# A change to a kernel

A Trainium2 kernel in Tile. Each change is traced through the code before it is run; then its result is given, and at the end why.

## The inputs

From the reference program:

~~~python
D_MODEL = 1024
BATCH = 1
SEQ = 1024
DEPTH = 1
D_FF = 2816
HEAD_DIM = 64
NSA_HEADS = 8
NSA_KV_GROUPS = 2
NSA_HPG = NSA_HEADS // NSA_KV_GROUPS
CMP_BLOCK = 32
CMP_STRIDE = 16
CMP_HIDDEN = 256
SEL_BLOCK = 64
SEL_TOP_N = 16
SEL_Q_BLOCK = 64
WINDOW = 512
WIN_Q_BLOCK = 128
FOX_HEADS = 8
FOX_Q_BLOCK = 128
MEM_LEN = 256
MEM_HEADS = 4
MEM_HEAD_DIM = D_MODEL // MEM_HEADS
NUM_BUCKETS = 32
MAX_DISTANCE = 128
RMS_EPS = 1e-6
NEG_INF = -1e30
FORCE_BONUS = 1e4
NSA_Q = NSA_HEADS * HEAD_DIM
NSA_KV = NSA_KV_GROUPS * HEAD_DIM
FOX_W = FOX_HEADS * HEAD_DIM
IN_SPLITS = (NSA_Q, NSA_KV, NSA_KV, NSA_KV, NSA_KV, NSA_KV, NSA_KV, 3 * NSA_HEADS,
             FOX_W, FOX_W, FOX_W, FOX_HEADS, D_MODEL, D_MODEL)
IN_WIDTH = NSA_Q + 6 * NSA_KV + 3 * NSA_HEADS + 3 * FOX_W + FOX_HEADS + 2 * D_MODEL
kernel_name = 'hybrid_nsa_fox_macaron'
~~~

The reference program's inputs, by name, type and shape:

~~~text
x: float32 [1, 1024, 1024]
mem: float32 [1, 256, 1024]
rel_bias_table: float32 [32, 8]
ffn1_norm: float32 [1, 1024]
ffn1_w_gate: float32 [1, 1024, 2816]
ffn1_w_up: float32 [1, 1024, 2816]
ffn1_w_down: float32 [1, 2816, 1024]
mix_norm: float32 [1, 1024]
mix_w_in: float32 [1, 1024, 4896]
mix_b_forget: float32 [1, 8]
cmp_pos_k: float32 [1, 32, 64]
cmp_pos_v: float32 [1, 32, 64]
cmp_k_w1: float32 [1, 2048, 256]
cmp_k_w2: float32 [1, 256, 64]
cmp_v_w1: float32 [1, 2048, 256]
cmp_v_w2: float32 [1, 256, 64]
w_up_nsa: float32 [1, 512, 1024]
w_up_fox: float32 [1, 512, 1024]
mix_w_out: float32 [1, 1024, 1024]
mem_q_norm: float32 [1, 1024]
mem_kv_norm: float32 [1, 1024]
mem_w_q: float32 [1, 1024, 1024]
mem_w_kv: float32 [1, 1024, 2048]
mem_w_o: float32 [1, 1024, 1024]
ffn2_norm: float32 [1, 1024]
ffn2_w_gate: float32 [1, 1024, 2816]
ffn2_w_up: float32 [1, 1024, 2816]
ffn2_w_down: float32 [1, 2816, 1024]
final_norm: float32 [1024]
~~~

## The kernel

This version passes the check below. Parts that the changes do not touch are left out, as marked.

~~~python
import math
from contextlib import ExitStack
import numpy as np
import concourse.bass as bass
import concourse.tile as tile
from concourse import mybir
from concourse.masks import make_identity
F32 = mybir.dt.float32
F32R = mybir.dt.float32r
BF16 = mybir.dt.bfloat16
AF = mybir.ActivationFunctionType
ALU = mybir.AluOpType
# ... lines 13 to 15 left out
P = 128
S = 1024
D = 1024
NT = S // P
KC = D // P
# ... lines 21 to 37 left out
    def col(key, w, c0, n=P):
# ... lines 39 to 56 left out
    for j, (k0, k1) in enumerate(((0, 3), (3, 6), (6, 8))):
# ... lines 58 to 94 left out
def _arrays(inputs):
# ... lines 96 to 109 left out
    return {k: np.ascontiguousarray(v) for k, v in arrays.items()}, index
# ... lines 111 to 120 stand in the diff
        self.on, self.run, self.after, self.uses = on, run, after, uses
        self.rank, self.delay, self.table = rank, delay, table
        self.heirs, self.missing = [], len(after)
        self.engine = self.start = self.end = None
        for a in after:
            a.heirs.append(self)
        for u in uses:
            u.users += 1
class Plan:
# ... lines 130 to 137 stand in the diff
        acc = [(x, False) for x in reads] + [(x, True) for x in writes]
        acc = [(x if isinstance(x, tuple) else (x, None), w) for x, w in acc]
        for (b, key), w in acc:
            for k, o, ww in b.log:
# ... lines 142 to 147 left out
                uses[id(b)] = b
# ... lines 149 to 155 stand in the diff
    @staticmethod
    def lag(a, b):
        if a == b:
            return {"DVE": 128.0, "ACT": 142.0}.get(a, 0.0)
        return 200.0 if a == "PE" else 235.0 if b == "PE" else 75.0 if a == "POOL" else 170.0 if b == "POOL" else 135.0
    def room(self, o, far):
        t, n = 0.0, {}
        for u in o.uses:
            if not u.open:
                pool, cap = self.caps[u.tag]
                for key, free in ((pool, self.pools[pool]), ("." + u.tag, cap)):
# ... lines 167 to 173 stand in the diff
        free = dict.fromkeys(("PE", "ACT", "DVE", "POOL", "SP"), 0.0)
        table = None
        ready = [o for o in self.ops if not o.missing]
        by_rank, low, done = sorted(self.ops, key=lambda o: o.rank), 0, []
        while len(done) < len(self.ops):
# ... lines 179 to 196 left out
            if o.table and o.table != table:
                table, cost = o.table, cost + 1300.0
            o.start, o.engine, o.end = t, e, t + cost + o.delay
            free[e] = t + cost
            for u in o.uses:
# ... lines 202 to 214 stand in the diff
            for h in o.heirs:
                h.missing -= 1
                if not h.missing:
                    ready.append(h)
        self.total = max(o.end for o in done)
# ... lines 220 to 241 stand in the diff
        return [self.t[hf][s][k // 2]()[:, (k % 2) * 512 + a:(k % 2) * 512 + b] for s in range(2)]
class Forms:
    SUMS = {1: ((0, 0), (1, 1), 1), 2: ((0, 0),), 3: ((0, 1), (1, 1), -1), 4: ((1, 0), (0, 0), -1), 5: ((1, 1),),
# ... lines 245 to 251 stand in the diff
        return [self.t[i][s][k // 2]()[:, (k % 2) * 512:(k % 2) * 512 + 512] for s in range(2)]
class Block:
    def __init__(self, ctx, tc, io, index):
# ... lines 255 to 271 left out
        self.pools = {n: pool(n, k, **({"space": PSUM} if n == "ps" else {})) for n, k in POOLS.items()}
        self.plan = Plan(POOLS, TAGS)
        self.r, self.rate = 0.0, 1.0
        self.turn = Buf(None, None)
# ... lines 276 to 288 stand in the diff
    def act(self, n, run, reads, writes, count=1, sbuf=False, acc=False, table=None, rank=None, hold=()):
        ns = 0.833 * n + 53 * count + sbuf * 40 + 93 * acc
        self.plan.op({"ACT": ns}, lambda _: run(), reads, writes, self.r if rank is None else rank, table=table,
                     hold=hold)
    def dve(self, ns, run, reads, writes, rank=None, delay=0.0):
        self.plan.op({"DVE": ns}, lambda _: run(), reads, writes, self.r if rank is None else rank, delay)
    def pool(self, ns, run, reads, writes, rank=None):
        self.plan.op({"POOL": ns}, lambda _: run(), reads, writes, self.r if rank is None else rank)
    def dma(self, nbytes, run, reads, writes, rank=None):
        self.plan.op({"SP": max(60.0, nbytes / 350.0)}, lambda _: run(), reads, writes,
                     self.r if rank is None else rank, 2000.0)
    def mm3(self, out, a, b, first, last, more=False):
        mm = self.nc.tensor.matmul
        mm(out, a[0], b[0], start=first, stop=False, skip_group_check=more)
        mm(out, a[0], b[1], start=False, stop=False, skip_group_check=more)
        mm(out, a[1], b[0], start=False, stop=last, skip_group_check=more)
# ... lines 305 to 307 left out
    def split(self, n, src, hi, lo, reads, wh, wl, scale=None, count=1, rank=None, sbuf=False):
        nc = self.nc
        def f():
            for s, h in zip(src(), hi()):
                if scale is None:
                    nc.scalar.copy(h, s)
                else:
                    nc.scalar.activation(h, s, AF.Copy, scale=scale)
        def g():
            for s, h, l in zip(src(), hi(), lo()):
                if scale is None:
                    nc.vector.tensor_sub(l, s, h.bitcast(F32))
                else:
                    nc.vector.scalar_tensor_tensor(l, s, scale, h.bitcast(F32), op0=ALU.mult, op1=ALU.subtract)
        self.act(n, f, reads, wh, count=count, rank=rank, sbuf=sbuf, hold=[b[0] if isinstance(b, tuple) else b for b in wl])
        self.dve(1.04 * n + 70 * count, g, list(reads) + list(wh), wl, rank=rank)
    def weight(self, key, lead=14.0):
        nc = self.nc
        raw, hi, lo = self.buf("wr"), self.buf("w", F32R), self.buf("w", F32R)
# ... lines 327 to 331 left out
    def gain(self, name, lead=20.0):
# ... lines 333 to 341 left out
        key = lambda j: j if parts > 1 else None
# ... lines 343 to 370 left out
        hf, off = t // 4, (t % 4) * P
        put = lambda s, k: H.t[hf][s][k // 2]().rearrange("p (k t) -> p k t", k=2)[:, :, off:off + P]
        self.norm_T(x, g, put, lambda s, j: H.t[hf][s][2 * j:2 * j + 2], t % 4)
    def proj(self, key, hT, evac, lead=14.0):
        w = self.weight(key, lead)
        for hf in range(2):
            ps = self.buf("mm")
# ... lines 378 to 384 stand in the diff
    def sum_on(self, n, out, a, b, sign, reads, writes, rank=None):
        nc = self.nc
        op = ALU.add if sign > 0 else ALU.subtract
        self.dve(1.04 * n + 70, lambda: nc.vector.tensor_tensor(out(), a(), b(), op=op), reads, writes, rank)
    def left_sums(self, key0, key1, lead=12.0):
        nc = self.nc
        raw = [self.buf("wa") for _ in range(2)]
        for b, key in zip(raw, (key0, key1)):
# ... lines 393 to 396 left out
        def make(i):
            parts, rank = self.LEFT[i], self.r - lead
            w, src = self.buf("wf", F32R), [raw[ij[0]] for ij in parts[:2]]
            if len(parts) == 1:
                val, rd = lambda: quarter(parts[0]), src
            else:
                t = self.buf("ws")
                self.sum_on(512, t, lambda: quarter(parts[0]), lambda: quarter(parts[1]), parts[2], src, [t], rank)
                val, rd = t, [t]
            self.act(512, lambda: nc.scalar.copy(w()[:, 0:512], val()), rd, [(w, 0)], sbuf=True, rank=rank + 3)
            self.dve(603, lambda: nc.vector.tensor_sub(w()[:, 512:1024], val(), w()[:, 0:512].bitcast(F32)),
                     rd + [(w, 0)], [(w, 1)], rank=rank + 3)
            return w
        return make
    def seven(self, key0, key1, F, use, apart=False):
        nc = self.nc
        make = self.left_sums(key0, None if apart else key1)
        x, y, z = (self.buf("z") for _ in range(3))
        vt = self.buf("vt")
        v, d = lambda: vt()[:, 0:512], lambda: vt()[:, 512:1024]
        def product(i, bank, first):
            w = make(i)
            for k in range(4):
# ... lines 420 to 439 stand in the diff
        use(1, 1, d, [(vt, 1)])
        product(7, z, False)
        self.dve(603, lambda: sub(v, z), [z], [(vt, 0)])
        use(0, 0, v, [(vt, 0)])
    def norm_forms(self, x, g, F, t):
        nc, off, half = self.nc, (t % 4) * P, t // 4
        xn = self.buf("xn")
        self.rms(x, g, xn, slack=1000.0)
        raw = F.raw[t] = self.buf("R" if half else "xs")
        for j in range(2):
# ... lines 450 to 453 left out
            self.pe(436, tr, [xn], [ps])
# ... lines 455 to 460 stand in the diff
            src = [(F.raw[4 * ij[1] + t % 4], ij[0]) for ij in parts[:2]]
# ... lines 462 to 467 left out
            put = lambda s, i=i: [F.t[i][s][a]().rearrange("p (k t) -> p k t", k=2)[:, :, off:off + P] for a in range(2)]
# ... lines 469 to 474 stand in the diff
        def parts(c):
            sg = [self.buf("sg") for _ in range(2)]
            at = lambda i, j, sg=sg: sg[i]()[:, j * 512:j * 512 + 512]
            def gate(i, j, view, reads, sg=sg, at=at):
                self.act(512, lambda: nc.scalar.activation(at(i, j), view(), AF.Silu), reads, [(sg[i], j)], table="silu")
# ... lines 480 to 483 left out
            for i, parts in self.LEFT.items():
# ... lines 485 to 493 left out
                self.dma(262144, lambda i=i, c=c, val=val: nc.sync.dma_start(gd[i]()[c], val()), rd, [(gd[i], c)])
# ... lines 495 to 503 stand in the diff
                s = early[c][j] if c < AHEAD else next(rows[c])
                for _ in s:
                    pass
            next(rows[c])
        return gd
    def ffn_down(self, n, gd, x, done):
        nc, H = self.nc, NFF // 2
        R = {i: v for i, v in Forms.SUMS.items()}
# ... lines 512 to 516 left out
        def load(i, k, m, lead=10.0):
# ... lines 518 to 534 left out
            for b, tag in ((raw, "gf"), (src[0], "df")):
# ... lines 536 to 540 left out
                made.append(hl)
            return made
        def stage(i, bank, first, evac):
            def one(k, q, t, g, w):
# ... lines 545 to 551 stand in the diff
                if k < H - 3:
# ... lines 553 to 582 left out
    def memory_kv(self, lead):
# ... lines 584 to 586 left out
        mT = [[self.buf("mT", F32R) for _ in range(2)] for _ in range(2)]
# ... lines 588 to 596 left out
        at = lambda k, a, b: [mT[s][k // 4]()[:, (k % 4) * 256 + a:(k % 4) * 256 + b] for s in range(2)]
        def keys(c):
            w, ps, kt = self.weight(("mk", c)), self.buf("mm"), self.buf("cc", F32R)
            for j in range(2):
# ... lines 601 to 607 stand in the diff
        def values(ch):
            mT = [[self.buf("mT", F32R) for _ in range(2)] for _ in range(2)]
            for s, j in ((s, j) for j in range(2) for s in range(2)):
                self.dma(524288, lambda s=s, j=j: nc.sync.dma_start(mT[s][j]().bitcast(F32), md[s][j]()), [md[s][j]], [mT[s][j]],
# ... lines 612 to 614 left out
            for j in range(4):
                w = self.weight(("mv", ch, j))
                for t in range(2):
                    def run(j=j, t=t, w=w):
                        for q in range(2):
# ... lines 620 to 626 stand in the diff
                for s in range(2):
                    self.dma(262144, lambda s=s, t=t, vt=vt: nc.sync.dma_start(self.vd[ch][t]()[:, s, :], vt[s]().bitcast(F32)),
                             [vt[s]], [(self.vd[ch][t], s)])
        return [lambda c=c: keys(c) for c in range(8)] + [lambda ch=ch: values(ch) for ch in range(2)]
    def compress(self, hT):
# ... lines 632 to 636 left out
        blocks = []
        self.compressed = kcc, vcs
        for which in "kv":
            kc = [self.buf("kc") for _ in range(2)]
            def clear(kc=kc):
# ... lines 642 to 661 stand in the diff
            pos, w2r = self.buf("cs"), self.buf("cs")
            w2 = self.buf("cs", F32R)
            self.dma(8192, lambda wi=wi, pos=pos: nc.sync.dma_start(pos()[:, 0:16], io["pos"][wi]), [], [pos], self.r - 20)
# ... lines 665 to 683 left out
            for j in range(4):
                w1 = self.weight(("c" + which, j))
                def run(j=j, w1=w1, fl=fl, ph=ph):
                    for q in range(4):
# ... lines 688 to 694 stand in the diff
            def cube(v=v, u=u):
                nc.vector.tensor_mul(u(), v(), v())
                nc.vector.tensor_scalar(u(), u(), 0.044715, 1.0, op0=ALU.mult, op1=ALU.add)
# ... lines 698 to 715 left out
                def run(po=po, wv=wv, hv=hv):
                    for q in range(2):
                        self.mm3(po()[0:64, 0:P], wv(q), hv(q, 0, P), q == 0, q == 1)
# ... lines 719 to 727 left out
                    def run(g=g, po=po, wv=wv, hv=hv):
                        for q in range(2):
                            self.mm3(po()[0:64, 0:64], hv(q, 64 * g, 64 * g + 64), wv(q), q == 0, q == 1)
# ... lines 731 to 742 left out
        ps = self.buf("mm")
# ... lines 744 to 750 left out
    def small_columns(self, hT, V):
        nc = self.nc
        self.gate = self.keep([P, NT, 24], "gate")
        area = self.buf("area")
        gf = lambda: area()[:, 0:NT * 32].rearrange("p (t n) -> p t n", n=32)
        ws = [self.weight(("sv", j)) for j in range(3)]
        for t in range(NT):
            ps = self.buf("mm")
            off = (t % 4) * P
            for j, (k0, k1) in enumerate(((0, 3), (3, 6), (6, 8))):
                def run(t=t, k0=k0, k1=k1, off=off, ps=ps):
# ... lines 762 to 768 stand in the diff
                       [ps], vb, vb, count=4)
            self.act(32, lambda t=t, ps=ps: nc.scalar.copy(gf()[:, t, :], ps()[:, 2 * P:VW]), [ps], [(area, t)])
        gate = self.gate
# ... lines 772 to 808 left out
        ps, pt = self.buf("mm"), self.buf("mm")
        flat = lambda t: t.rearrange("p h b -> p (h b)")
# ... lines 811 to 819 left out
    def proj_q(self, key, hT, Q, hi_at, **k):
        def evac(hf, ps):
            sl = slice(hf * 512, hf * 512 + 512)
            for e in range(2):
                h0 = hi_at[e]
                self.split(512, lambda e=e: [ps()[64 * e:64 * e + 64, :]], lambda e=e, h0=h0: [Q[e]()[h0:h0 + 64, sl]],
                           lambda e=e, h0=h0: [Q[e]()[64 - h0:128 - h0, sl]], [ps], [(Q[e], hf)], [(Q[e], hf)], scale=-0.125)
        self.proj(key, hT, evac, **k)
# ... lines 828 to 849 left out
        def evac(hf, ps):
            vt, pt = self.buf("t"), self.buf("mm")
            self.act(512, lambda: nc.scalar.copy(vt(), ps()), [ps], [vt])
            def tr():
                for q in range(4):
                    self.tr(pt()[:, q * P:(q + 1) * P], vt()[:, q * P:(q + 1) * P])
            self.pe(436, tr, [vt], [pt])
            for e in range(2):
                v = lambda s, e=e: [V[e]()[:, hf * 512:hf * 512 + 512].rearrange("p (t n) -> p t n", n=P)[:, :, 64 * s:64 * s + 64]]
                self.split(256, lambda e=e: [pt().rearrange("p (q h d) -> p q h d", h=2, d=64)[:, :, e, :]],
                           lambda v=v: v(0), lambda v=v: v(1), [pt], [(V[e], hf)], [(V[e], hf)])
# ... lines 861 to 864 left out
        def evac(hf, ps):
            t = self.buf("t")
            self.act(512, lambda: nc.scalar.activation(t(), ps(), AF.Tanh, scale=0.5), [ps], [t], table="exp")
            self.dma(262144, lambda: nc.sync.dma_start(self.gd[name][c]()[:, hf * 512:hf * 512 + 512], t()),
                     [t], [(self.gd[name][c], hf)])
        self.proj(key, hT, evac, **k)
    def group(self, kind, i, nb, r, Q, K1, K2, V, bias, out, unit, last=True, k0=0, mask=None, cmp=None, gate=None):
        nc = self.nc
        mm = nc.tensor.matmul
        rank = self.r
        pe = lambda ns, run, reads, writes: self.plan.op({"PE": ns}, lambda _: run(), reads, writes, rank)
        keys = lambda bs, b: [(x, h) for x in bs for h in range((b + 3) // 4)]
        p, m, l = [self.buf("p") for _ in range(2)], [self.buf("sm") for _ in range(2)], self.buf("sm")
        total = 0.0
        row = [nb[e] * P for e in range(2)]
        z = lambda e: p[e]()[:, 896:960]
        for e in range(2):
# ... lines 882 to 887 left out
            for j, (b, w) in enumerate(pieces):
                end = j == len(pieces) - 1
                st = self.buf("s")
                def scores(e=e, b=b, w=w, end=end, st=st):
                    q = Q[e]()[:, i[e] * P:(i[e] + 1) * P]
                    c = max(2, w) * P
                    ks = slice((k0 + b) * P, (k0 + b) * P + c)
                    mm(st()[:, 0:c], q, K1()[:, ks], start=True, stop=False)
# ... lines 896 to 902 stand in the diff
                    def masked(w=w, st=st):
# ... lines 904 to 917 left out
            def exps(e=e, j=len(pieces) - 1):
                nc.scalar.activation(p[e]()[:, 0:row[e]], p[e]()[:, 0:row[e]], AF.Exp, bias=m[e]()[:, j:j + 1], scale=-1.0,
                                     accum_out=l()[:, e:e + 1])
                if cmp:
                    nc.scalar.activation(z(e), z(e), AF.Exp, bias=m[e]()[:, 2:3], scale=-1.0, accum_out=l()[:, 2 + e:3 + e])
# ... lines 923 to 931 stand in the diff
                    nc.scalar.activation(p[e]()[:, 0:row[e]], p[e]()[:, 0:row[e]], AF.Copy, scale=l()[:, e:e + 1])
# ... lines 933 to 944 left out
        pv = unit["pv"]
        for j, (b0, n) in enumerate(banks):
# ... lines 947 to 957 left out
            def prod(b0=b0, n=n, j=j, hi=hi, lo=lo, blocks=blocks):
                for b in range(n):
                    v = cmp[2]() if blocks else V()[:, (k0 + b0 + b) * P:(k0 + b0 + b + 1) * P]
                    stop = last and j == len(banks) - 1 and b == n - 1
# ... lines 962 to 969 stand in the diff
                for j in range(2):
                    nc.scalar.copy(t()[0:64, j * 256:j * 256 + 256], pv()[64 * j:64 * j + 64, 0:256])
# ... lines 972 to 981 left out
    def ttr_min(self, out, a, b, init, acc):
        self.nc.vector.tensor_tensor_reduce(out=out, in0=a, in1=b, op0=ALU.add, op1=ALU.min,
                                            scale=1.0, scalar=init, accum_out=acc)
# ... lines 985 to 991 stand in the diff
        nc = self.nc
        gates = self.gates
        u = lambda tag, n=2: [self.buf(tag, F32R) for _ in range(n)]
        self.oc = []
        def gate(n):
            keys = [gates.pop(0) for _ in range(min(n, len(gates)))]
            return [lambda k=k: self.proj_gate(k, hT) for k in keys]
# ... lines 999 to 1009 left out
        for c in range(4):
            r0 = self.r
            bias, be = [self.buf("b") for _ in range(2)], self.buf("be")
# ... lines 1013 to 1025 stand in the diff
                com = dict(kind="nsa", i=(i, i), r=64 * g, Q=Q, unit=unit, bias=bias, out=(oc, i))
                self.group(nb=(i + 1, i + 1), K1=K[0][0][g], K2=K[0][1][g], V=V[0][g], last=False,
                           gate=lambda i=i, h=h: self.gate()[:, i, 8 + h:10 + h], **com)
# ... lines 1029 to 1036 left out
        for j in range(4):
            r0, cur, work = self.r, fox, []
            if j < 3:
                fox, work = fox_set(j + 1)
# ... lines 1041 to 1048 stand in the diff
                self.dma(524288, lambda j=j, e=e, cb=cb: nc.sync.dma_start(cb(), self.cd()[2 * j + e:2 * j + e + 1, :].to_broadcast([P, S])),
                         [self.cd], [cb], self.r - 6)
# ... lines 1051 to 1073 left out
        nc, src = self.nc, self.oc[c]
# ... lines 1075 to 1082 left out
    def up(self, name, gname, c, o, w, put):
# ... lines 1084 to 1086 left out
        for hf in range(2):
            sl = slice(hf * 512, hf * 512 + 512)
            ps = self.buf("mm")
            for k in range(4):
# ... lines 1091 to 1097 stand in the diff
            more()
# ... lines 1099 to 1116 left out
                def put(hf, c=c):
                    v, va, sl = self.buf("v"), self.va[c], slice(hf * 512, hf * 512 + 512)
                    def more():
                        self.pool(1200, lambda: nc.gpsimd.tensor_add(v(), v(), va()[:, sl]), [(va, hf)], [v])
                        self.split(512, lambda: [v()], lambda: [y.at(hf, c)[0]], lambda: [y.at(hf, c)[1]], [v],
                                   [(y.t[hf][0][c // 2], c % 2)], [(y.t[hf][1][c // 2], c % 2)], scale=0.5)
                    return v, [v], more
                self.up("ub", "gb", c, o, w, put)
        return y
    def out_proj(self, name, y, x, done, halves=(range(NT),)):
        nc = self.nc
        for ts, ch in ((ts, ch) for ts in halves for ch in range(2)):
            ws = [self.weight((name, ch, j), 16.0 - 4 * j) for j in range(4)]
            for t in ts:
                po, hf, off = self.buf("acc"), t // 4, (t % 4) * P
                for k in range(KC):
# ... lines 1133 to 1139 stand in the diff
                self.dve(602, add, [po], [(x[t], ch)])
                if ch == 1:
                    done(t)
    def cross(self, hT):
        nc = self.nc
        qs = [[self.buf("q", F32R) for _ in range(2)] for _ in range(8)]
        raw = [[self.buf("or") for _ in range(4)] for _ in range(2)]
        def project(c):
            def evac(hf, ps):
                sl = slice(hf * 512, hf * 512 + 512)
                self.split(512, lambda: [ps()], lambda: [qs[c][0]()[:, sl]], lambda: [qs[c][1]()[:, sl]],
                           [ps], [(qs[c][0], hf)], [(qs[c][1], hf)], scale=-0.0625)
            self.proj(("mq", c), hT, evac)
        def head(h):
# ... lines 1154 to 1161 left out
            for hf in range(2):
                pts = [self.buf("T") for _ in range(2)]
                for q in range(4):
                    tok = slice((4 * hf + q) * P, (4 * hf + q + 1) * P)
                    ps, p, st = self.buf("s"), self.buf("px"), self.buf("sm")
                    def scores(ps=ps, tok=tok):
# ... lines 1168 to 1174 stand in the diff
                        p()[:, 0:256], ps()[:, 0:256], AF.Exp, bias=st()[:, 0:1], scale=-1.0, accum_out=st()[:, 1:2]),
                        [ps], [p, st], acc=True, table="exp")
                    self.dve(85, lambda st=st: nc.vector.reciprocal(st()[:, 2:3], st()[:, 1:2]), [], [st])
# ... lines 1178 to 1193 left out
                for j in range(2):
                    po = self.buf("mm")
                    for b in range(2):
# ... lines 1197 to 1203 stand in the diff
                    self.plan.op({"ACT": 480, "DVE": 602}, out, [po], [(o, j)], self.r)
        r = self.r
        for c in range(2):
            project(c)
# ... lines 1208 to 1215 stand in the diff
        for hf in range(2):
            for h in range(4):
                self.split(1024, lambda hf=hf, h=h: [raw[hf][h]()], lambda hf=hf, h=h: [o.t[hf][0][h]()],
                           lambda hf=hf, h=h: [o.t[hf][1][h]()], [raw[hf][h]], [o.t[hf][0][h]], [o.t[hf][1][h]])
        return o
    def run(self):
        nc, io = self.nc, self.io
        xd = [self.dram([P, D], f"xd{t}") for t in range(NT)]
        self.gd = {n: [self.dram([P, S], f"{n}{c}") for c in range(8)] for n in ("ga", "gb")}
        late = [4, 5, 6, 7, 0, 1, 2, 3]
        def load(src, reads=None, order=range(NT), lead=16.0, step=1.0):
# ... lines 1227 to 1231 left out
        def then(x, name, store, H, norm):
            g = self.gain(name)
            def done(t):
                if store:
                    self.dma(524288, lambda: nc.sync.dma_start(xd[t](), x[t]()), [x[t]], [xd[t]])
                norm(x[t], g, H, t)
            return H, done
        self.r = -20.0
        keys = self.memory_kv(0.0)
        values = [keys.pop(), keys.pop()][::-1]
# ... lines 1242 to 1247 left out
        F = Forms(self, "F")
# ... lines 1249 to 1254 left out
        self.load_x = lambda order: load(lambda t: io["x"][t], order=order)
# ... lines 1256 to 1275 stand in the diff
        y = self.combine_b()
        x = load(lambda t: xd[t](), xd)
        hT3, done = then(x, "mem_q_norm", True, Halves(self, "h"), self.norm_into)
# ... lines 1279 to 1281 left out
        F, done = then(x, "ffn2_norm", True, Forms(self, "F"), self.norm_forms)
        self.out_proj("mo", o, x, done, (late,))
        gd = self.ffn_up("2", F)
# ... lines 1285 to 1288 left out
        def final(t):
# ... lines 1290 to 1292 left out
            for j in range(parts):
                self.dma(P * n * 4, lambda j=j: nc.sync.dma_start(io["out"][t][:, j * n:(j + 1) * n], out()[:, j * n:(j + 1) * n]),
                         [(out, j if parts > 1 else None)], [])
        self.load_x = lambda order: load(lambda t: xd[t](), xd, order=order)
# ... lines 1297 to 1304 stand in the diff
    io = {}
    for name, a in arrays.items():
        io[name] = nc.dram_tensor(f"in_{name}_dram", a.shape, mybir.dt.from_np(a.dtype), kind="ExternalInput").ap()
    io["out"] = nc.dram_tensor("out_0_dram", (NT, P, D), F32, kind="ExternalOutput").ap()
# ... lines 1309 to 1319 left out
~~~

## The check

Each version is built for the chip and then run in the instruction-level simulator with its race detector on. The run must end, and the outputs must be finite and agree with the reference within bounds. A version can fail by a data race, a semaphore race, a deadlock, NaN or inf, wrong values, a read of memory that it has not written, or a refusal by the build. The simulator fills memory that was never written with NaN and refuses most reads of bytes that still belong to an earlier tile. Tile gives a tile its slot at its first write; tiles of one tag take their slots in the order in which the code first writes them, while other ready work may be reordered; a deadlock over slots is found when the kernel is built. The race detector takes semaphore waits and drains, with what follows from them, as order. Queue order serves between TensorE's matmuls and transposes, except in the row-tile case below; on another engine it does not order a compute instruction's write after an earlier compute instruction's read, whatever the distance. It also counts as data races, when nothing orders them, two engines on one PSUM bank and 32-partition quadrant, reads included; two matmuls from different row tiles of one tiling mode into one bank and quadrant; and two Pool instructions in which different Q7 cores both read or both write the same 16 partitions, the cores being counted from each operand's start partition. A wait on an engine's compute instruction covers its earlier compute instructions. Most reads of SBUF or PSUM bytes last written under another tensor's name are refused, padding included.

## Change 1, to the kernel above

~~~diff
--- before.py
+++ after.py
@@ -111,10 +111,10 @@
 class Buf:
     def __init__(self, tag, make):
         self.tag, self.make, self.tile = tag, make, None
-        self.users, self.open, self.until, self.log = 0, False, 0.0, []
+        self.users, self.open, self.until, self.log, self.slot = 0, False, 0.0, [], None
     def __call__(self):
         if self.tile is None:
-            self.tile = self.make()
+            self.tile = self.make(self.slot)
         return self.tile
 class Op:
     def __init__(self, on, run, after, uses, rank, delay, table):
@@ -130,8 +130,8 @@
     AHEAD, NEAR = 110.0, 12.0
     KEEP = {"u": 6, "h": 2, "ps": 1, "sm": 4}
     def __init__(self, pools, caps):
-        self.pools = {n: [0.0] * k for n, k in pools.items()}
-        self.caps = {t: (n, [0.0] * k) for t, (n, k) in caps.items()}
+        self.pools = {n: [(0.0, j) for j in range(k)] for n, k in pools.items()}
+        self.caps = {t: (n, [(0.0, j) for j in range(k)]) for t, (n, k) in caps.items()}
         self.ops = []
     def op(self, on, run, reads=(), writes=(), rank=0.0, delay=0.0, table=None, hold=()):
         after, uses = {}, {}
@@ -149,7 +149,7 @@
         o = Op(on, run, list(after.values()), list(uses.values()), rank, delay, table)
         for (b, key), w in acc:
             if w:
-                b.log = [e for e in b.log if key is not None and e[0] != key and e[1] is not o]
+                b.log = [e for e in b.log if key is not None and e[0] != key]
             b.log.append((key, o, w))
         self.ops.append(o)
         return o
@@ -167,7 +167,7 @@
                     k = n.get(key, 0)
                     if len(free) <= k + (self.KEEP.get(key, 0) if far else 0):
                         return None
-                    t = max(t, free[k])
+                    t = max(t, free[k][0])
                     n[key] = k + 1
         return t
     def order(self, eps=60.0):
@@ -202,13 +202,13 @@
                 pool, cap = self.caps[u.tag]
                 if not u.open:
                     u.open = True
-                    self.pools[pool].pop(0)
+                    u.slot = self.pools[pool].pop(0)[1]
                     cap.pop(0)
                 u.users -= 1
                 u.until = max(u.until, o.end + 200.0)
                 if not u.users:
                     for f in (self.pools[pool], cap):
-                        f.append(u.until)
+                        f.append((u.until, u.slot))
                         f.sort()
             ready.remove(o)
             done.append(o)
@@ -220,22 +220,26 @@
         return sorted(done, key=lambda o: o.start)
 TAGS = {
     "x": ("u", 8), "h": ("u", 16), "w": ("u", 10), "wr": ("u", 3), "g": ("u", 8), "xn": ("u", 4), "gain": ("u", 2),
-    "Q": ("u", 4), "K1": ("u", 4), "K2": ("u", 6), "V": ("u", 4), "b": ("u", 3), "p": ("u", 4), "area": ("u", 1),
-    "kc": ("u", 4), "flat": ("u", 2), "fl": ("u", 4), "mT": ("u", 4), "m": ("u", 1),
+    "Q": ("u", 4), "K1": ("u", 4), "K2": ("u", 6), "V": ("u", 4), "b": ("u", 3), "p": ("u", 5), "area": ("u", 1),
+    "kc": ("u", 4), "kr": ("u", 3), "flat": ("u", 2), "fl": ("u", 4), "mT": ("u", 4), "m": ("u", 1),
     "oc": ("u", 2), "raw": ("u", 2), "o": ("u", 16), "va": ("u", 8), "tg": ("u", 2), "kv": ("u", 4),
     "q": ("u", 8), "or": ("u", 8),
     "F": ("u", 28), "R": ("u", 4), "wa": ("u", 4), "wf": ("u", 6), "sg": ("u", 4), "vt": ("u", 4),
     "da": ("u", 6), "dg": ("u", 3), "df": ("u", 6), "gf": ("u", 6), "vb": ("u", 2), "xs": ("u", 4),
     "sil": ("h", 3), "gu": ("h", 3), "pt": ("h", 4), "t": ("h", 2), "be": ("h", 1), "v": ("h", 2), "cs": ("h", 4),
     "px": ("h", 4), "ct": ("h", 6), "cc": ("h", 2), "ws": ("h", 4), "gs": ("h", 3), "fs": ("h", 4),
-    "s": ("ps", 3), "T": ("ps", 2), "pv": ("ps", 1), "mm": ("ps", 4), "acc": ("ps", 4),
+    "s": ("ps", 3), "T": ("ps", 2), "pv": ("ps", 1), "mm": ("ps", 3), "acc": ("ps", 4),
     "z": ("ps", 6), "y": ("ps", 8), "T4": ("ps", 4),
     "sm": ("sm", 24),
 }
 POOLS = {"u": 46, "h": 8, "ps": 8, "sm": 24}
 class Halves:
-    def __init__(self, blk, tag):
-        self.t = [[[blk.buf(tag, F32R) for _ in range(KC // 2)] for _ in range(2)] for _ in range(2)]
+    def __init__(self, blk, tag, F=None):
+        new = lambda n: [[blk.buf(tag, F32R) for _ in range(n)] for _ in range(2)]
+        if F is None:
+            self.t = [new(KC // 2) for _ in range(2)]
+        else:
+            self.t = [[a + b for a, b in zip(F.t[2], new(2))], [a + b for a, b in zip(new(2), F.t[5])]]
     def bufs(self, hf, k):
         return [self.t[hf][s][k // 2] for s in range(2)]
     def at(self, hf, k, a=0, b=512):
@@ -245,7 +249,7 @@
             6: ((0, 0), (0, 1), 1), 7: ((1, 0), (1, 1), 1)}
     def __init__(self, blk, tag):
         self.t = {i: [[blk.buf(tag, F32R) for _ in range(2)] for _ in range(2)] for i in self.SUMS}
-        self.raw = {}
+        self.raw, self.kept = {}, None
     def bufs(self, i, k):
         return [self.t[i][s][k // 2] for s in range(2)]
     def at(self, i, k):
@@ -276,13 +280,13 @@
     def buf(self, tag, dtype=F32):
         pool = TAGS[tag][0]
         n = {"u": 1024, "h": 512, "ps": 512, "sm": 8}[pool]
-        return Buf(tag, lambda: self.pools[pool].tile([P, n], dtype, name=tag, tag=pool, bufs=POOLS[pool]))
+        return Buf(tag, lambda slot: self.pools[pool].tile([P, n], dtype, name=tag, tag=f"{pool}{slot}", bufs=1))
     def dram(self, shape, name):
         t = self.dr.tile(shape, F32, name=name)
-        return Buf(None, lambda: t)
+        return Buf(None, lambda _: t)
     def keep(self, shape, name, dtype=F32):
         t = self.const.tile(shape, dtype, name=name)
-        return Buf(None, lambda: t)
+        return Buf(None, lambda _: t)
     def pe(self, ns, run, reads, writes):
         self.plan.op({"PE": ns}, lambda _: run(), reads, writes, self.r)
         self.r += ns * self.rate / 1000
@@ -378,7 +382,7 @@
             for k in range(KC):
                 def run(hf=hf, k=k, ps=ps):
                     self.mm3(ps(), [z()[:, k * P:(k + 1) * P] for z in w], hT.at(hf, k), k == 0, k == KC - 1)
-                self.pe(648, run, list(w) + hT.bufs(hf, k), [ps])
+                self.pe(681, run, list(w) + hT.bufs(hf, k), [ps])
             evac(hf, ps)
     LEFT = {1: ((0, 0), (1, 1), 1), 2: ((1, 0), (1, 1), 1), 3: ((0, 0),), 4: ((1, 1),), 5: ((0, 0), (0, 1), 1),
             6: ((0, 0), (1, 0), -1), 7: ((1, 1), (0, 1), -1)}
@@ -420,20 +424,22 @@
                 def run(k=k):
                     self.mm3(bank(), [w()[:, s * 512 + k * P:s * 512 + (k + 1) * P] for s in range(2)], F.at(i, k),
                              first and k == 0, k == 3, not first)
-                self.pe(648, run, [w] + F.bufs(i, k), [bank])
+                self.pe(681, run, [w] + F.bufs(i, k), [bank])
         sub = lambda out, b: nc.vector.tensor_sub(out(), v(), b())
         product(3, z, True)
         self.act(512, lambda: nc.scalar.copy(v(), z()), [z], [(vt, 0)])
+        if apart:
+            yield
         product(5, z, False)
         use(0, 1, z, [z])
-        yield
         if apart:
+            yield
             make = self.left_sums(key0, key1)
         product(4, y, True)
         self.dve(603, lambda: nc.vector.tensor_add(v(), y(), v()), [y], [(vt, 0)])
+        product(1, x, True)
         product(2, y, False)
         use(1, 0, y, [y])
-        product(1, x, True)
         self.dve(603, lambda: nc.vector.tensor_add(v(), x(), v()), [x], [(vt, 0)])
         product(6, y, False)
         self.dve(603, lambda: sub(d, y), [y, (vt, 0)], [(vt, 1)])
@@ -455,6 +461,10 @@
             def out(en, ps=ps, j=j):
                 (nc.scalar.copy if en == "ACT" else nc.vector.tensor_copy)(raw()[:, j * 512:j * 512 + 512], ps())
             self.plan.op({"ACT": 480, "DVE": 602}, out, [ps], [(raw, j)], self.r)
+        if F.kept:
+            d, j = F.kept[half], 1 - half
+            self.dma(262144, lambda: nc.sync.dma_start(
+                d()[:, :, off:off + P], raw()[:, j * 512:j * 512 + 512].rearrange("p (k t) -> p k t", k=4)), [(raw, j)], [(d, t % 4)])
         part = lambda ij: F.raw[4 * ij[1] + t % 4]()[:, ij[0] * 512:ij[0] * 512 + 512]
         for i in (5, 3) if half else (4, 2, 1, 6, 7):
             parts, rank = F.SUMS[i], self.r + LATER.get(i, 0.0)
@@ -469,6 +479,68 @@
             view = lambda val=val: [val()[:, a * 256:a * 256 + 256].rearrange("p (k t) -> p k t", k=2) for a in range(2)]
             self.split(512, view, lambda p=put: p(0), lambda p=put: p(1), rd, [(b, t % 4) for b in F.t[i][0]],
                        [(b, t % 4) for b in F.t[i][1]], count=2, sbuf=True, rank=rank)
+    def mix_pairs(self, F, pairs, ahead):
+        nc = self.nc
+        self.raw = {}
+        def maker(keys):
+            dst = []
+            for n, c in keys:
+                if n in ("ga", "gb"):
+                    dst.append(self.gd[n][c])
+                else:
+                    self.raw[n, c] = self.dram([P, S], f"raw_{n}{c}")
+                    dst.append(self.raw[n, c])
+            def use(i, j, view, reads):
+                d, gate = dst[i], keys[i][0] in ("ga", "gb")
+                put = lambda src: nc.sync.dma_start(d()[:, j * 512:j * 512 + 512], src)
+                if not gate and i == j:
+                    self.dma(262144, lambda: put(view()), reads, [(d, j)])
+                    return
+                t = self.buf("t")
+                if gate:
+                    self.act(512, lambda: nc.scalar.activation(t(), view(), AF.Tanh, scale=0.5), reads, [t], table="exp")
+                else:
+                    self.act(512, lambda: nc.scalar.copy(t(), view()), reads, [t])
+                self.dma(262144, lambda: put(t()), [t], [(d, j)])
+            return use
+        gens = [self.seven(a, b, F, maker((a, b)), n < ahead) for n, (a, b) in enumerate(pairs)]
+        for g in 2 * gens[:ahead]:
+            next(g)
+        for g in gens:
+            for _ in g:
+                pass
+    def plain(self, F):
+        hT = Halves(self, "h", F)
+        for half in range(2):
+            for a in range(2):
+                raw, w = self.buf("wr"), [hT.t[half][s][a + (0 if half else 2)] for s in range(2)]
+                self.dma(524288, lambda half=half, a=a, raw=raw: self.nc.sync.dma_start(
+                    raw().rearrange("p (k t) -> p k t", k=2), F.kept[half]()[:, 2 * a:2 * a + 2, :]), [F.kept[half]], [raw], self.r - 14)
+                self.split(1024, lambda raw=raw: [raw()], lambda w=w: [w[0]()], lambda w=w: [w[1]()], [raw], [w[0]], [w[1]],
+                           rank=self.r - 8, sbuf=True)
+        return hT
+    def load_rows(self, name, e, lead=12.0, rank=None):
+        raw, d = self.buf("kr"), self.raw[name]
+        r = self.r - lead if rank is None else rank
+        for a in range(2):
+            self.dma(262144, lambda a=a: self.nc.sync.dma_start(raw()[64 * a:64 * a + 64, :], d()[64 * e:64 * e + 64, :]), [d],
+                     [(raw, a)], r)
+        return raw, r + 4
+    def load_k(self, name, K1, K2):
+        for e in range(2):
+            raw, r = self.load_rows(name, e)
+            self.split(1024, lambda raw=raw: [raw()], lambda e=e: [K1[e]()], lambda e=e: [K2[e]()], [raw], [K1[e]], [K2[e]],
+                       rank=r, sbuf=True)
+    def load_q(self, name, Q, hi_at, lead=14.0):
+        nc = self.nc
+        for e in range(2):
+            raw, r = self.load_rows(name, e, lead)
+            lo = slice(64 - hi_at[e], 128 - hi_at[e])
+            self.act(1024, lambda raw=raw, e=e: nc.scalar.activation(Q[e](), raw(), AF.Copy, scale=-0.125), [raw], [Q[e]],
+                     sbuf=True, rank=r)
+            self.dve(1135, lambda raw=raw, e=e, lo=lo: nc.vector.scalar_tensor_tensor(
+                Q[e]()[lo, :], raw()[lo, :], -0.125, Q[e]()[lo, :].bitcast(F32), op0=ALU.mult, op1=ALU.subtract),
+                [raw], [Q[e]], rank=r)
     def ffn_up(self, n, F, between={}):
         nc, H = self.nc, NFF // 2
         gd = {i: self.dram([H, P, 512], f"gd{n}_{i}") for i in self.LEFT}
@@ -495,9 +567,8 @@
             yield
         rows = [parts(c) for c in range(H)]
         early = {c: [next(rows[c]) for _ in range(2)] for c in range(AHEAD)}
-        for c in range(AHEAD):
-            for s in early[c]:
-                next(s)
+        for s in 2 * sum(early.values(), []):
+            next(s)
         for c in range(H):
             between.get(c, lambda: None)()
             for j in range(2):
@@ -545,7 +616,7 @@
                 def run():
                     self.mm3(bank[t](), [b()[:, q * 512 + t * P:q * 512 + (t + 1) * P] for b in g],
                              [b()[:, q * 512:q * 512 + 512] for b in w], first and k == 0, k == H - 1, not first)
-                self.pe(648, run, g + w, [bank[t]])
+                self.pe(681, run, g + w, [bank[t]])
             held = []
             for k, m in groups:
                 g, w = load(i, k, m)
@@ -601,7 +672,7 @@
                 def run(j=j):
                     for k in range(4 * j, 4 * j + 4):
                         self.mm3(ps()[:, 0:256], [z()[:, k * P:(k + 1) * P] for z in w], at(k, 0, 256), k == 0, k == KC - 1)
-                self.pe(1308, run, list(w) + [mT[s][j] for s in range(2)], [ps])
+                self.pe(1440, run, list(w) + [mT[s][j] for s in range(2)], [ps])
             self.split(256, lambda: [ps()[:, 0:256]], lambda: [kt()[:, 0:256]], lambda: [kt()[:, 256:512]], [ps], [(kt, 0)], [(kt, 1)])
             self.dma(262144, lambda: nc.sync.dma_start(self.kd[c]().rearrange("p s n -> p (s n)"), kt().bitcast(F32)),
                      [kt], [self.kd[c]])
@@ -620,7 +691,7 @@
                             k = 2 * j + q
                             self.mm3(pv[t](), at(k, t * P, t * P + P), [z()[:, q * 512:q * 512 + 512] for z in w],
                                      k == 0, k == KC - 1)
-                    self.pe(1296, run, list(w) + [mT[s][j // 2] for s in range(2)], [pv[t]])
+                    self.pe(1362, run, list(w) + [mT[s][j // 2] for s in range(2)], [pv[t]])
             for t in range(2):
                 vt = [self.buf("cc", F32R) for _ in range(2)]
                 self.split(512, lambda t=t: [pv[t]()], lambda vt=vt: [vt[0]()], lambda vt=vt: [vt[1]()], [pv[t]], [vt[0]], [vt[1]])
@@ -642,20 +713,11 @@
                 for g in range(2):
                     nc.gpsimd.memset(kc[g]()[64:P, S - 1:S], 0.0)
             self.pool(200, clear, [], [(b, "end") for b in kc])
-            def evac(hf, ps, kc=kc):
-                for g in range(2):
-                    for e in range(2):
-                        def run(en, g=g, e=e):
-                            src, dst = ps()[64 * g:64 * g + 64, :], kc[g]()[64 * e:64 * e + 64, :]
-                            if e == 0:
-                                src, dst = src, dst[:, hf * 512:hf * 512 + 512]
-                            elif hf == 0:
-                                src, dst = src[:, 1:512], dst[:, 0:511]
-                            else:
-                                dst = dst[:, 511:1023]
-                            (nc.scalar.copy if en == "ACT" else nc.vector.tensor_copy)(dst, src)
-                        self.plan.op({"ACT": 480, "DVE": 602}, run, [ps], [(kc[g], (hf, e))], self.r)
-            self.proj((which + "c", 0), hT, evac)
+            d = self.raw[which + "c", 0]
+            for g in range(2):
+                for e in range(2):
+                    self.dma(262144, lambda g=g, e=e, kc=kc, d=d: nc.sync.dma_start(
+                        kc[g]()[64 * e:64 * e + 64, 0:S - e], d()[64 * g:64 * g + 64, e:S]), [d], [(kc[g], e)], self.r - 10)
             blocks.append(kc)
         def chain(wi, which):
             kc = blocks[wi]
@@ -688,7 +750,7 @@
                         a = 4 * j + q
                         self.mm3(ph()[:, 0:256], [z()[:, (a % 8) * P:(a % 8 + 1) * P] for z in fl[a // 8]],
                                  [z()[:, q * 256:(q + 1) * 256] for z in w1], a == 0, a == 15)
-                self.pe(1308, run, list(w1) + fl[j // 2], [ph])
+                self.pe(1440, run, list(w1) + fl[j // 2], [ph])
             vu = self.buf("cs")
             v, u = (lambda vu=vu: vu()[:, 0:256]), (lambda vu=vu: vu()[:, 256:512])
             self.act(256, lambda v=v, ph=ph: nc.scalar.copy(v(), ph()[:, 0:256]), [ph], [(vu, 0)])
@@ -762,7 +824,7 @@
                     for k in range(k0, k1):
                         w = [z()[:, (k - k0) * VW:(k - k0 + 1) * VW] for z in ws[k0 // 3]]
                         self.mm3(ps()[:, 0:VW], hT.at(t // 4, k, off, off + P), w, k == 0, k == KC - 1)
-                self.pe(370 * (k1 - k0), run, list(ws[j]) + sum([hT.bufs(t // 4, k) for k in range(k0, k1)], []), [ps])
+                self.pe(400 * (k1 - k0), run, list(ws[j]) + sum([hT.bufs(t // 4, k) for k in range(k0, k1)], []), [ps])
             v4 = lambda s, t=t: [V[j // 2][j % 2]()[:, t * P + 64 * s:t * P + 64 * s + 64] for j in range(4)]
             vb = [(V[j // 2][j % 2], t // 4) for j in range(4)]
             self.split(256, lambda ps=ps: [ps()[:, 64 * j:64 * j + 64] for j in range(4)], lambda v=v4: v(0), lambda v=v4: v(1),
@@ -896,7 +958,7 @@
                     mm(st()[:, 0:c], q, K2()[:, ks], start=False, stop=True)
                     if cmp and end:
                         mm(st()[:, 448:512], q.bitcast(F32), cmp[0](), start=True, stop=True)
-                ns = 2 * max(w * P, 256) / 2.4 + 6 + (110 if cmp and end else 0)
+                ns = 2 * max(w * P, 256) / 2.4 + 27 + (110 if cmp and end else 0)
                 total += ns
                 pe(ns, scores, keys([K1, K2], k0 + b + max(2, w)) + [(Q[e], i[e] // 4)] + ([cmp[0]] if cmp else []), [st])
                 if mask is not None and (end if kind == "fox" else j == 0):
@@ -923,9 +985,9 @@
             self.act(row[e] + (80 if cmp else 0), exps, [m[e]], [p[e], (l, e)], count=4 if cmp else 2, sbuf=True, acc=2 if cmp else 1,
                      table="exp", rank=rank)
         k = 4 if cmp else 2
-        self.dve(82, lambda: nc.vector.reciprocal(l()[:, 0:k], l()[:, 0:k]), [], [l], rank)
+        self.dve(100, lambda: nc.vector.reciprocal(l()[:, 0:k], l()[:, 0:k]), [], [l], rank)
         if gate is not None:
-            self.dve(70, lambda: nc.vector.tensor_mul(l()[:, 0:k], l()[:, 0:k], gate()), [self.gate], [l], rank)
+            self.dve(100, lambda: nc.vector.tensor_mul(l()[:, 0:k], l()[:, 0:k], gate()), [self.gate], [l], rank)
         for e in range(2):
             def scale(en, e=e):
                 if en == "ACT":
@@ -962,8 +1024,8 @@
                     for y in (hi, lo):
                         mm(pv()[:, 0:256], v, y()[:, b * 256:b * 256 + 256], start=unit["fresh"], stop=stop and y is lo)
                         unit["fresh"] = False
-            pe(218 * n, prod, [hi, lo] + ([cmp[2]] if blocks else keys([V], k0 + b0 + n)), [pv])
-            total += 436 * n
+            pe(240 * n, prod, [hi, lo] + ([cmp[2]] if blocks else keys([V], k0 + b0 + n)), [pv])
+            total += 458 * n
         if last:
             t, (oc, key) = self.buf("t"), out
             def halves():
@@ -985,7 +1047,7 @@
     def side(self, r0, r1, work):
         d = (r1 - r0) / max(1, len(work))
         for n, f in enumerate(work):
-            self.r, self.rate = r0 + n * d, d / 10.4
+            self.r, self.rate = r0 + n * d, d / 10.9
             f()
         self.r, self.rate = r1, 1.0
     def attention(self, hT, kcs, Q, K, V):
@@ -1013,13 +1075,15 @@
             self.r = r0 - 6
             self.bias_tile(c, bias, be)
             if c < 3:
-                Qn, h0 = u("Q"), 64 * ((c + 1) // 2)
-                work = [lambda: self.proj_q(("qn", c + 1), hT, Qn, (h0, h0))]
+                Qn, h0, work = u("Q"), 64 * ((c + 1) // 2), []
+                self.r = r0 + 45.0
+                self.load_q(("qn", c + 1), Qn, (h0, h0))
+                self.r = r0
             else:
                 fox, work = fox_set(0)
             work += gate(GATES[c])
-            r1 = r0 + 49.0 + 10.4 * len(work)
-            self.r, self.rate = r0, (r1 - r0) / 49.0
+            r1 = r0 + 51.0 + 10.9 * len(work)
+            self.r, self.rate = r0, (r1 - r0) / 51.0
             oc, g, h = self.buf("oc"), c // 2, 2 * c
             for i in range(NT):
                 k0, unit = max(0, i - 4), {}
@@ -1041,8 +1105,8 @@
             else:
                 work = self.combine_a()
             work += gate(GATES[4 + j])
-            r1 = r0 + 26.0 + 10.4 * len(work)
-            self.r, self.rate = r0, (r1 - r0) / 26.0
+            r1 = r0 + 27.0 + 10.9 * len(work)
+            self.r, self.rate = r0, (r1 - r0) / 27.0
             oc = self.buf("oc")
             for e in range(2):
                 cb = self.buf("b")
@@ -1091,7 +1155,7 @@
                 def run(k=k, ps=ps, sl=sl):
                     at = ((c % 2) * 4 + k) * P
                     self.mm3(ps(), [z()[:, at:at + P] for z in w], [z()[:, sl] for z in o[k]], k == 0, k == 3)
-                self.pe(648, run, list(w) + o[k], [ps])
+                self.pe(681, run, list(w) + o[k], [ps])
             dst, wr, more = put(hf)
             self.dve(602, lambda ps=ps, sl=sl, dst=dst: nc.vector.scalar_tensor_tensor(
                 dst(), tg()[:, sl], 1.0, ps(), op0=ALU.add, op1=ALU.mult), [ps, tg], wr)
@@ -1133,7 +1197,7 @@
                     def run(k=k, po=po, hf=hf, off=off, ws=ws):
                         self.mm3(po(), y.at(hf, k, off, off + P),
                                  [z()[:, (k % 2) * 512:(k % 2) * 512 + 512] for z in ws[k // 2]], k == 0, k == KC - 1)
-                    self.pe(648, run, list(ws[k // 2]) + y.bufs(hf, k), [po])
+                    self.pe(681, run, list(ws[k // 2]) + y.bufs(hf, k), [po])
                 def add(t=t, ch=ch, po=po):
                     xs = x[t]()[:, ch * 512:ch * 512 + 512]
                     nc.vector.tensor_add(xs, po(), xs)
@@ -1168,7 +1232,7 @@
                         for j in range(2):
                             self.mm3(ps()[:, 0:256], [z()[:, tok] for z in qs[2 * h + j]],
                                      [kt()[:, j * 512 + s * 256:j * 512 + s * 256 + 256] for s in range(2)], j == 0, j == 1)
-                    self.pe(654, scores, [(z, hf) for j in range(2) for z in qs[2 * h + j]] + [kt], [ps])
+                    self.pe(720, scores, [(z, hf) for j in range(2) for z in qs[2 * h + j]] + [kt], [ps])
                     self.dve(340, lambda ps=ps, st=st: nc.vector.tensor_reduce(st()[:, 0:1], ps()[:, 0:256], axis=AX, op=ALU.min),
                              [ps], [st])
                     self.act(256, lambda ps=ps, p=p, st=st: nc.scalar.activation(
@@ -1197,7 +1261,7 @@
                         def prod(j=j, b=b, po=po, pt=pt):
                             self.mm3(po(), [vt()[:, b * 512 + s * 256 + j * P:b * 512 + s * 256 + (j + 1) * P] for s in range(2)],
                                      [z() for z in pt[b]], b == 0, b == 1)
-                        self.pe(648, prod, [vt] + pt[b], [po])
+                        self.pe(681, prod, [vt] + pt[b], [po])
                     o = raw[hf][h]
                     def out(en, j=j, po=po, o=o):
                         (nc.scalar.copy if en == "ACT" else nc.vector.tensor_copy)(o()[:, j * 512:j * 512 + 512], po())
@@ -1208,8 +1272,8 @@
         for h in range(4):
             r0 = self.r
             nxt = [lambda c=c: project(c) for c in (2 * h + 2, 2 * h + 3) if c < 8]
-            r1 = r0 + 12.6 + 10.4 * len(nxt)
-            self.r, self.rate = r0, (r1 - r0) / 12.6
+            r1 = r0 + 13.5 + 10.9 * len(nxt)
+            self.r, self.rate = r0, (r1 - r0) / 13.5
             head(h)
             self.side(r0, r1, nxt)
         o = Halves(self, "h")
@@ -1256,20 +1320,26 @@
         gd = self.ffn_up("1", F, {2: values[0], 3: values[1]})
         x = []
         self.r += 170.0
-        hT2, done = then(x, "mix_norm", True, Halves(self, "h"), self.norm_into)
+        F = Forms(self, "F")
+        F.kept = [self.dram([P, 4, 512], f"kept{j}") for j in range(2)]
+        F, done = then(x, "mix_norm", True, F, self.norm_forms)
         self.r -= 170.0
         self.ffn_down("1", gd, x, done)
         K = [[[self.buf(n, F32R) for _ in range(2)] for n in ("K1", "K2")] for _ in range(2)]
         V = [[self.buf("V", F32R) for _ in range(2)] for _ in range(2)]
         Q = [self.buf("Q", F32R) for _ in range(2)]
+        pairs = [(("ga", 0), ("ga", 1)), (("ga", 2), ("ga", 3)), (("kc", 0), ("vc", 0)), (("ks", 0), ("kw", 0)),
+                 (("qn", 0), ("qn", 1)), (("qn", 2), ("qn", 3))] + [(("gb", 2 * j), ("gb", 2 * j + 1)) for j in range(NB)]
+        self.mix_pairs(F, pairs, MAHEAD)
+        self.gates = [("ga", c) for c in range(4, 8)] + [("gb", c) for c in range(2 * NB, 8)]
+        hT2 = self.plain(F)
         chains = self.compress(hT2)
-        for n, k in zip(("ks", "kw"), K):
-            self.proj_k((n, 0), hT2, *k)
         chains[0]()
         self.small_columns(hT2, V)
         chains[1]()
-        self.proj_q(("qn", 0), hT2, Q, (0, 0))
-        self.gates = [("ga", c) for c in range(8)] + [("gb", c) for c in range(8)]
+        for n, k in zip(("ks", "kw"), K):
+            self.load_k((n, 0), *k)
+        self.load_q(("qn", 0), Q, (0, 0))
         for _ in range(G0):
             self.proj_gate(self.gates.pop(0), hT2)
         self.attention(hT2, self.compressed, Q, K, V)
@@ -1297,8 +1367,8 @@
         self.ffn_down("2", gd, x, final)
         for o in self.plan.order():
             o.run(o.engine)
-GATES = (3, 3, 3, 1, 1, 1, 1, 0)
-G0, AHEAD = 3, 1
+GATES = (4, 4, 3, 1, 0, 0, 0, 0)
+G0, AHEAD, MAHEAD, NB = 0, 2, 2, 0
 LATER = {4: 8.0, 2: 11.0, 1: 14.0, 6: 17.0, 7: 20.0}
 def build(nc, arrays, index):
     import concourse.tile as _tile
~~~

### Trace

1. Hunks in order.
- `Buf`: new `slot`; `make(self.slot)`.
- `Plan`: free lists become (time, slot) pairs; the log filter loses `e[1] is not o`; `room` and `order` follow.
- `TAGS`: `p` 5, new `kr` 3, `mm` 3. `Halves` may borrow F.t[2] and F.t[5]. `Forms.kept`.
- `buf`: tag `f"{pool}{slot}"`, bufs=1. `dram`, `keep`: one-argument lambdas.
- Cost constants (648 to 681 and others): model only.
- `seven`: two yields when `apart`; product 1 moved before product 2.
- `norm_forms`: DMA of half of each raw tile to `F.kept`.
- New `mix_pairs`, `plain`, `load_rows`, `load_k`, `load_q`.
- `ffn_up`: each early generator is advanced twice; AHEAD 2.
- `compress`: `kc` filled by DMA from DRAM.
- `attention`: `load_q` for the next head pair; gate counts. `run`: forms for mix_norm, then pairs, `plain`, loads.

2. Slots. Can a new tile claim a slot whose old tile is still used later in the code? `room` returns at least `free[k][0]` for each slot needed, and `order` pops the earliest pairs: `u.slot = self.pools[pool].pop(0)[1]`. A freed pair carries `u.until`, at least the last op's end plus 200. Any next opener starts no earlier, and `sorted(done, key=lambda o: o.start)` emits it after every old user. One tag with bufs=1 therefore sees old accesses, then the new first write. The cap list carries slot numbers that nothing reads. Sizes within one pool tag are equal (1024 words for `u`, F32 or F32R), so the 46, 8, 8 and 24 slots occupy what the shared tags did. PSUM stays at eight banks.

3. `hold` opens `wl` before its write. The slot is fixed then and the tile is made at the later call, before its release. `Buf(None, None)` for `turn` shows no call in the printed lines. Printed `dram` and `keep` accept the argument.

4. Log filter. An op writing (b,0) then (b,1): the old filter dropped its own first entry when handling the second; the new one keeps it, since key 0 differs from 1. With key None everything prior is cleared and the op's own entry stands in. Later readers depend on at least as much as before.

5. `seven`, does the new order keep the sums? z holds M3, v = M3, z = M3+M5 is emitted as C01. y = M4, v = M4+M3. x = M1, v = M1+M4+M3. y = M4+M2 is C10. y then gains M6, so d = v−y = M1+M3−M2+M6, which is C11. LEFT 7 is A11−A01, the negated factor, so z = M3+M5−M7 and v−z = M1+M4−M5+M7, which is C00. Moving product 1 changes no value: x is its own bank, and only y's first add precedes it.

6. Generators. `2 * gens[:ahead]` gives g0, g1, g0, g1; each `apart` one stops after M3 and again after C01. Before the second yield only LEFT 3 and 5 are used, (0,0) and (0,1), both from key0's raw tile. The full pair is loaded after. Generators with n ≥ 2 never yield and run to the end. In `ffn_up` four early sevens hold four z banks; x and y of the first bring `z` to 6 of 6. `vt` is 4 of 4, and `sg` is two per c, 4 of 4. The line passing `apart` in `parts` is left out; two `next` calls need it true for c < AHEAD.

7. Can banks lock? Four z banks plus four `T4` fill eight, but a `T4` bank is released by its evacuation into raw, which waits on no z product. With `acc` the same holds: the add releases it. In mix_pairs only two early z banks stand beside ffn_down's y banks. No cycle shows in the printed lines; the scheduler's choice lines are left out.

8. `norm_forms`. A form index (k half, token half) reads `F.raw[4*ij[1]+t%4]` at `ij[0]*512`. Half 0 stores j=1, half 1 stores j=0, each [P,4,128] into columns off..off+127 of `[P,4,512]`. Four tiles t%4 = 0..3 fill all 512 columns. For half 0, `src` indexes F.raw[4+t%4] when the op is recorded, so half-1 tiles must call `done` first. ffn_down's order of `done` is in lines left out, so this remains a risk and not a finding.

9. `plain`. F.t[2] is (0,0): k 0..3 of tokens 0..511. F.t[5] is (1,1): k 4..7 of tokens 512..1023. `Halves` puts new buffers at list positions 2,3 for half 0 and 0,1 for half 1; `a + (0 if half else 2)` writes exactly those. Kept chunks 2a, 2a+1 land as two runs of 512, the layout `at` reads with `(k%2)*512`. Reading `F.kept[half]` with key None depends on all four keyed writes. Every byte has a writer before its read.

10. `mix_pairs` outputs. C(i,j) goes to row block keys[i], columns j*512..+511. Direct DMAs occur only for i == j, where the view is `vt`, in SBUF; z and y, in PSUM, pass through ScalarE into `t`. The Trainium skill's PSUM page says DMA cannot reach PSUM, and this branch respects it. All four quadrants are written, so each [P,S] DRAM tile is whole. Closures bind `t`, `d` and `j` per call.

11. `load_rows` copies rows 64e..64e+63 to both partition halves of `kr`. `load_q`: ScalarE writes all 128 partitions of Q with the rounded −0.125 multiple, then VectorE subtracts on `lo`. With hi_at 0, lo is 64..127; with 64 it is 0..63. Both SBUF inputs start in the same quadrant, which the VectorE page of the Trainium skill asks for. The in-place write follows the ScalarE write through the `Q[e]` log, and Tile puts the wait between.

12. `load_k`: K1 has the high part on both halves, K2 the low part on both. Scores are qhi·khi + qlo·khi + qhi·klo + qlo·klo, whichever half holds qhi. The last term belongs to the exact product, so accuracy does not suffer.

13. `compress`: e=0 writes columns 0..1023 of partitions 0..63; e=1 writes 0..1022 of 64..127 from source columns 1..1023; the memset covers column 1023 there. The shift matches the removed copies. The readers' keys are left out; reads of the whole tile would depend on both.

14. Gates. Pairs yield ga 0..3; the list holds ga 4..7 and gb 0..7, twelve keys; GATES sums 4+4+3+1 = 12, with G0 = 0 and NB = 0. All sixteen exist before `combine_b`; ga ends within the NSA phase. `load_q` for c+1 = 1..3 reads raw_qn1..3, written by the two qn pairs. `work` is defined on both branches.

15. Block selection: SEL_TOP_N is 16 and 1024/64 gives 16 blocks, so the small rounding change of the seven-product form cannot change which blocks are kept.

16. Weighing. The riskiest new access is the borrowed F.t[2] and F.t[5] beside the reloaded quarters; it closes on the index in `plain`. Slot reuse closes on `room` with `u.until`. Remaining doubt lies in left-out lines: `apart` in `parts`, the token order of ffn_down, and the scheduler's progress at full caps. No printed line leads to a failure, so a pass is forecast.

Verdict before the run: it passes the check (chance of passing: 72 in 100).

### Result

The version deadlocked.

~~~text
DeadlockException: Deadlock detected!
Tile kc_6554 (needed by I-6555, InstMemset from kernel.py::714) is waiting for a slot of tag 'u17' of pool 'u' (bufs=1); all of that tag's slots are held by wr_6137.
Tile wf_6576 (needed by I-6577, InstTensorCopy from kernel.py::410) is waiting for a slot of tag 'u11' of pool 'u' (bufs=1); all of that tag's slots are held by kc_6552.
If the tiles on a line above must be live at the same time, raise bufs= for their tag or give some of them another tag.
  line 1387, in kernel: feeds = build(nc, arrays, index)
  line 1379, in build: with _tile.TileContext(nc) as tc, ExitStack() as ctx, tc.manual_schedule():
~~~

## Trying a fix

The Pool memset of `clear` waits for kc_6554's slot `u17`, held by wr_6137; the ScalarE copy into wf_6576 waits for `u11`, held by kc_6552. Both kc tiles are thus made before earlier owners finish. `clear` writes key "end", the new DMAs keys 0 and 1, so nothing orders them. The DMAs, at rank `self.r - 10`, likely open kc first. `room` then skips the open Buf, and `clear`, without dependencies on an idle Pool, gets a start before that opening; `sorted` emits it there. Shared tags tolerated this; the numbered tags with bufs=1 set it off. Step 2 checked openers only. Every user must start no earlier than its Buf's opener. Clamping in `order` also covers `norm_forms`, whose two raw halves may go to different engines.

~~~diff
--- before.py
+++ after.py
@@ -113,4 +113,5 @@
         self.tag, self.make, self.tile = tag, make, None
         self.users, self.open, self.until, self.log, self.slot = 0, False, 0.0, [], None
+        self.since = 0.0
     def __call__(self):
         if self.tile is None:
@@ -197,4 +198,5 @@
             if o.table and o.table != table:
                 table, cost = o.table, cost + 1300.0
+            t = max([t] + [u.since for u in o.uses])
             o.start, o.engine, o.end = t, e, t + cost + o.delay
             free[e] = t + cost
@@ -203,4 +205,5 @@
                 if not u.open:
                     u.open = True
+                    u.since = o.start
                     u.slot = self.pools[pool].pop(0)[1]
                     cap.pop(0)
~~~

No user of a Buf can now start before the op that took its slot, and equal starts keep planning order under the stable sort. Each numbered slot therefore sees its owners one after another. No slot or byte is added. The clamp comes after the choice of op, so it may shift the plan, but it refuses nothing. A fault hidden behind the deadlock, in the new loads or in left-out lines, is the main remaining risk. Chance of passing: 70 in 100.

The patched version passed the check.

The pass bears out the cause, and the patch cures the fault: no user starts before its Buf's opener, and the numbered tags stay. That the DMAs opened `kc` first remains a likely reading of left-out lines. The patch gives up the memset's early place. A whole-tile write in `clear` would order the DMAs behind it, for `kc` alone. The `norm_forms` case was not tested apart; the patched version was not run on a chip.

## Why change 1 failed

A tag with one slot serves its tiles in the order of their first writes, and that order is the emission order. The plan's times therefore have to hold for every op on a buffer, whereas `if not u.open:` bounds the opener alone. Before the change a pool's tiles shared one tag, so an early first write could take any free slot of the pool.

On a chip. The build stops while the instructions are being ordered, so no program exists and nothing reaches a chip.

The trace in hindsight. Step 2 was right about the opener and went wrong in its conclusion: "One tag with bufs=1 therefore sees old accesses, then the new first write." It assumed that the op that opens a buffer is also its earliest by start. Step 16 rested on the same assumption when it said "Slot reuse closes on `room` with `u.until`." Its "No printed line leads to a failure" passed over `if not u.open:` in `room`, which leaves every later user unbounded by the slot's time.

Step 13 had the case in hand, a memset and DMAs that nothing orders among themselves, but checked only columns and coverage. Step 7 asked about locks for PSUM banks alone, although tiles of pool `u` were pinned to slots as well.

Step 5 has a loose sign: `LEFT` 6 is (0,0) minus (1,0), so with the emitted products d is M1+M3−M2−M6. The plus holds only with the sign of M6 reversed, which the step noted for 7 and not for 6.

To carry over. When a change pins each tile to one planned slot, check that every op on the tile, and not only the one that opened it in the plan, is emitted after the previous tenant's last use. A first write emitted earlier need not deadlock: after the previous tenant's first write it waits for the slot, and the build locks only where the release in turn needs work that this wait holds up; before that first write it takes the slot ahead of the planned tenant, which must then wait for it. Unordered first writers on different engines, such as a memset beside a DMA, are the case to try.
